# A change to a kernel

A Trainium2 kernel in raw Bass. Each change is traced through the code before it is run; then its result is given, and at the end why.

## The inputs

From the reference program:

~~~python
D_MODEL = 1024
BATCH = 1
SEQ = 256
DEPTH = 2
N_Q_HEADS = 8
N_KV_HEADS = 2
HEAD_DIM = 128
Q_GROUP = N_Q_HEADS // N_KV_HEADS
ATTN_WIDTH = N_Q_HEADS * HEAD_DIM
KV_WIDTH = N_KV_HEADS * HEAD_DIM
ROPE_AXIS_DIM = HEAD_DIM // 2
ROPE_THETA = 10000.0
GRID_W = 64
Q_BLOCK = 128
LRU_WIDTH = D_MODEL
LRU_BLOCKS = 8
LRU_BLOCK_W = LRU_WIDTH // LRU_BLOCKS
CONV_WIDTH = 4
CONV_PAD_LEFT = 2
CONV_PAD_RIGHT = 1
LRU_C = 8.0
N_BRANCHES = 2
IN_WIDTH = ATTN_WIDTH + 2 * KV_WIDTH + 2 * LRU_WIDTH + N_BRANCHES * D_MODEL
D_FF = 2816
N_EXPERTS = 8
TOP_K = 2
EXPERT_FF = 3584
N_DENSE = (DEPTH + 1) // 2
N_MOE = DEPTH // 2
N_MOD = 6
NORM_EPS = 1e-6
MEM_LEN = 256
MLA_HEADS = 6
MLA_NOPE = 64
MLA_ROPE = 32
MLA_V = 64
MLA_Q_RANK = 256
MLA_KV_RANK = 128
DIFF_HEADS = 6
DIFF_HD = 32
MOBA_HEADS = 4
MOBA_HD = 64
MOBA_BLOCK = 256
MOBA_TOPK = 3
MOBA_Q_CHUNK = 32
CROSS_HEADS = 4
CROSS_HD = D_MODEL // CROSS_HEADS
D_FF_2 = 4 * D_MODEL
EPS = 1e-6
NEG = -1e30
C_Q = MLA_Q_RANK
def setup_inputs(seed=0):
    out = dict(first_inputs(seed))
    for name, value in second_inputs(seed + 1).items():
        if name != "x":
            out[name + "_2"] = value
    return out
def setup_inputs(seed=0):
    import zlib
    import numpy as np
    out = dict(_drawn_inputs(seed))
    spreads = {}
    factors = {'q_norm_gain': 7.28,
     'k_norm_gain': 8.0,
     'lru_b_a': 8.0,
     'lru_b_x': 7.102,
     'router_b': 5.774,
     'attn_norm_2': 3.421,
     'mla_q_norm_2': 8.0,
     'mla_kv_norm_2': 8.0,
     'diff_lambda_q1_2': 3.888,
     'diff_lambda_k1_2': 8.0,
     'diff_sub_norm_2': 5.497,
     'cross_norm_2': 8.0,
     'mem_norm_2': 8.0,
     'final_norm_2': 2.878}
    for name, (base, spread) in spreads.items():
        noise = np.random.default_rng([zlib.crc32(name.encode()), seed]).standard_normal(out[name].shape)
        drawn = base * np.exp(spread * noise) if base else spread * noise
        out[name] = __import__('jax').numpy.asarray(drawn.astype(out[name].dtype))
    for name, factor in factors.items():
        out[name] = (out[name] * factor).astype(out[name].dtype)
    return out
~~~

## The kernel

This version passes the check below. Parts that the changes do not touch are left out, as marked.

~~~python
from contextlib import ExitStack
import math
import numpy as np
import concourse.bass as bass
from concourse import mybir
F32 = mybir.dt.float32
F32R = mybir.dt.float32r
I32 = mybir.dt.int32
ACT = mybir.ActivationFunctionType
ALU = mybir.AluOpType
X = mybir.AxisListType.X
P = 128
T = 256
TT = T // P
D = 1024
KD = D // P
# ... lines 17 to 24 left out
FF, EXPERTS, EFF = 2816, 8, 3584
# ... lines 26 to 29 left out
TURNS = EXPERTS + EXTRA
# ... lines 31 to 138 left out
    cut = events.index(("piece", 3 * 2 * GROUPS - 5, "up", GROUPS - 1, 1)) + 1
# ... lines 140 to 164 left out
class Tiles:
    def __init__(self):
        self.value, self.who, self.nth, self.bank, self.rotation = {}, {}, {}, {}, []
# ... lines 168 to 180 left out
        for l in range(L):
# ... lines 182 to 218 left out
            self.transposes("tr2", l)
            if l == 0:
                for kind, j in ffn_steps():
                    if (kind, j) == ("out", FT // 2 - 1):
                        for i in range(2 * TT - 1):
                            self.add(("ffn_out_part", i), "acc")
                    self.add(("ffn" if kind == "in" else "ffn_out", j), "dve" if kind == "in" else "acc")
# ... lines 226 to 231 stand in the diff
            self.add(("pa_first", l, 0), "acc")
            for t in range(TT):
                self.add(("pa", l, t), "act")
            self.add(("dqk_first", l, 0), "acc")
            for j in range(3):
# ... lines 237 to 253 left out
            self.add(memory_steps(l)[0], "acc")
# ... lines 255 to 335 left out
                self.add(memory_steps(l)[fill_at(s)[0]], "acc")
# ... lines 337 to 340 left out
    def add(self, key, who):
        self.value[key] = len(self.value) + 1
        self.who[key] = who
        if who != "acc":
            self.bank[key] = len(self.rotation)
            self.rotation.append(key)
            self.count[who] += 1
            self.nth[key] = self.count[who]
# ... lines 349 to 419 left out
        self.first_half, self.slot, self.ready, self.before = [], [], [], []
# ... lines 421 to 457 left out
    def add(self, key, last_read):
        self.items.append(key)
        self.last_read.append(last_read)
# ... lines 461 to 475 left out
def program(nc, I, out):
    plan, stream = Tiles(), Stream()
    with ExitStack() as ctx:
        sems = {}
        def sem(name):
            if name not in sems:
                sems[name] = ctx.enter_context(nc.semaphore(name))
            return sems[name]
# ... lines 484 to 491 left out
        ps = ctx.enter_context(nc.psum_tensor("ps", [P, 8, 512], F32))
# ... lines 493 to 498 left out
            def cut(self, *shape):
                n = int(np.prod(shape))
                v = arena[:, self.pos:self.pos + n]
                self.pos += n
                assert self.pos <= self.end, "the arena is full"
                if len(shape) == 1:
                    return v
                names = "abcd"[:len(shape)]
                return v.rearrange(f"p ({' '.join(names)}) -> p {' '.join(names)}",
                                   **dict(zip(names, shape)))
# ... lines 509 to 556 left out
        sg_at = one.pos
        one.cut(2 * KD * T + 3 * HALF_LINE)
        pp_at = one.pos
# ... lines 560 to 564 left out
        ones_row = Region(one.pos, P).cut(P)[0:1]
# ... lines 566 to 591 left out
        to_slots = Region(rope1_at, TT * P).cut(TT, P)
        to_tokens_at = expert.pos
        to_tokens = expert.cut(T)
        slot_index = expert.cut(P)
        y_at = expert.pos
        y_slots = expert.cut(D)
        y_hi_at = expert.pos
        weighted = Region(y_hi_at, TT * P).cut(TT, P)
        expert.cut(512)
        route_at = expert.pos
        silu_moe, hidden_moe = expert.cut(512), expert.cut(512)
        hi_at = expert.pos
# ... lines 604 to 614 left out
        before_me, all_ones = (Region(y_at + i * P, P).cut(P) for i in range(2))
        gain_row = Region(TT * D, D).cut(D)
        rpp = Region(y_at + 2 * TT * P, 512)
        rw = rpp.cut(KD, EXPERTS)
        rb = rpp.cut(EXPERTS)
        comb = Region(small_at, 22).cut(TT, TURNS)
        place = Region(small_at + 22, 24).cut(TT, TURNS + 1)
        rsm_at = Region(small_at + 46, 114)
        lg, eq, cum, w1, w2, top = (rsm_at.cut(TT, EXPERTS) for _ in range(6))
# ... lines 624 to 630 stand in the diff
        row_sum, row_index = rpp.cut(2 * TT), rsm_at.cut(2 * TT).bitcast(I32)
        of_turn = rpp.cut(2 * TT + 1, EXTRA, EXPERTS)
        of_turn_sum = rpp.cut(2 * TT + 1, EXTRA)
        two = Region(free_at, free_size)
        mask = two.cut(TT, T)
        dist = two.cut(TT, T)
        rope2 = two.cut(2, TT, ROPE // 2)
        inv_freq = two.cut(ROPE // 2)
        pipe_at = two.pos
# ... lines 640 to 644 left out
        cross_at = two.pos
# ... lines 646 to 718 left out
        value = plan.value
        ready = [sem(f"slot{h // 2}_{h % 2}_landed") for h in range(2 * RING_B)]
        pe_done = sem("pe_done")
        emptied = {"act": sem("act_emptied"), "dve": sem("dve_emptied")}
# ... lines 723 to 727 left out
        def bank(key):
            return ps[:, 4 + plan.bank[key] % 4, :]
        def acc(t, c):
            return ps[:, 2 * t + c, :]
        def wait_emptied(eng, key):
            eng.wait_ge(emptied[plan.who[key]], plan.nth[key])
        def full(eng, key):
            eng.wait_ge(pe_done, value[key])
# ... lines 736 to 833 left out
        def of_turn_at(first, per_turn, e, back=0):
# ... lines 835 to 891 left out
        def _(sp):
            for t in range(TT):
                sp.dma_start(x[:, t], I["x"][0, t * P:(t + 1) * P, :]).then_inc(sem(f"x_landed_{t}"), 16)
            def load(n):
                if stream.items[n][0] == "hold":
                    return
                if stream.before[n]:
                    sp.wait_ge(pe_done, max(value[stream.last_read[b]] for b in stream.before[n]))
                for dst, src in source(stream.items[n]):
                    sp.dma_start(dst, src).then_inc(ready[stream.first_half[n]], 16)
# ... lines 902 to 905 left out
            def load_turn(turn, expert, first):
                for i in range(per_turn):
                    n = stream.before_experts + i
                    s = stream.slot[n]
                    if not first:
                        before = stream.last_read[stream.before[n + per_turn][-1]]
                        sp.wait_ge(pe_done, (value[before] - turn_steps) + turn * turn_steps)
# ... lines 913 to 918 left out
                    elif stream.before[n]:
                        sp.wait_ge(pe_done, max(value[stream.last_read[b]] for b in stream.before[n]))
# ... lines 921 to 924 left out
                    dst, src = expert_source(what, expert, g, slot_mem(s))
                    sp.dma_start(dst, src).then_inc(ready[2 * s], 16)
# ... lines 927 to 942 left out
            sp.wait_ge(pe_done, value["moe_up", TURNS - 1, GROUPS - 1])
# ... lines 944 to 952 left out
        def _(pool):
            chain = [0]
            def link(ins):
                chain[0] += 1
                ins.then_inc(sem("pool_chain"), 1)
                pool.wait_ge(sem("pool_chain"), chain[0])
            def load(dst, src, name):
                pool.dma_start(dst, src).then_inc(sem(name), 16)
# ... lines 961 to 968 left out
            pool.wait_ge(pe_done, value["mr", 0, *FIRST_MODS[3]])
            for i, name in enumerate(("rope_cos", "rope_sin")):
                load(rope1[:, i], I[name].rearrange("(t p) f -> p t f", p=P), "rope1_landed")
            for l in range(L):
# ... lines 973 to 986 left out
                if l == 0:
                    pool.wait_ge(pe_done, value["yl", 0, 3])
# ... lines 989 to 997 left out
            pool.memset(all_ones, 1.0).then_inc(sem("route_constants"), 1)
# ... lines 999 to 1013 left out
            pool.wait_ge(pe_done, value["moe_down", TURNS - 1, GROUPS - 1])
            load(mem_nat, I["mem_2"][0].rearrange("(t p) d -> p t d", p=P), "mem_landed")
            pool.wait_ge(emptied["dve"], plan.nth["last_scatter", 2 * TT - 1])
# ... lines 1017 to 1038 left out
        def _(pe):
            freed_seen = {}
            def open_bank(key):
                n = plan.bank[key]
                if n >= 4:
                    before = plan.rotation[n - 4]
                    who, nth = plan.who[before], plan.nth[before]
                    if freed_seen.get(who, 0) < nth:
                        pe.wait_ge(emptied[who], nth)
                        freed_seen[who] = nth
                return bank(key)
            def done(mm):
                mm.then_inc(pe_done, 1)
# ... lines 1052 to 1061 left out
            def hT_ready(name, l):
                wait_emptied(pe, (name, l, 2))
                wait_emptied(pe, (name, l, 3))
# ... lines 1065 to 1067 left out
            def turn(name, l, src, sem_name, before):
# ... lines 1069 to 1108 left out
            def mix_weights(l, n):
                pe.wait_ge(sem("mix_rest_ready"), MIX_PIECES * l + n + 1)
                at, raw, rest, hi = mix_piece(l, n)
# ... lines 1112 to 1166 left out
            def weights_2(l, n):
                pe.wait_ge(sem("rest_ready_2"), N_2 * l + n + 1)
                at, raw, rest, hi = piece_2(l, n)
# ... lines 1170 to 1356 left out
            for l in range(L):
# ... lines 1358 to 1411 left out
                pe.wait_ge(sem("lru_split_ready"), l + 1)
                for c in range(2):
                    mix_T("yl", l, c, (lru_hi, lru_lo))
                modulation(l, 12)
                mix_out(l, (merged_hi, merged_lo))
                keep_busy(open_bank(("tr2", l, 0)), 8)
# ... lines 1418 to 1424 stand in the diff
                            mm = pe.matmul(acc(t, c), act[:, t * P:(t + 1) * P], w[:, m, c * 512:(c + 1) * 512],
                                           start=first, stop=last)
                    return mm
                if l == 0:
                    for n, (kind, j) in enumerate(steps_ffn):
# ... lines 1430 to 1462 left out
                                        for q in range(3):
                                            mm = out_part(t, c, m, q)
                                    if (t, c) != BY_TILE[-1]:
                                        done(mm)
                        done(mm)
# ... lines 1468 to 1487 stand in the diff
                who = plan.who[before]
                pe.wait_ge(emptied[who], (plan.nth[before] - turn_empties[who]) + e * turn_empties[who])
                return bank(key_of(1))
            def scatter(b, t, c, y_part):
                hot = to_tokens_hot[:, t * P:(t + 1) * P]
                pe.matmul(b, hot, y_part, start=True, stop=False)
                done(pe.matmul(b, hot, y_lo[:, c], start=False, stop=True))
            def first_gather():
                for half in range(2):
                    b = open_bank(("first_gather", half))
                    for i in range(4):
                        k = 4 * half + i
                        for t in range(TT):
                            mm = pe.matmul(b[:, i * P:(i + 1) * P], xn_moe[:, t, k * P:(k + 1) * P],
                                           to_slots[:, t], start=(t == 0), stop=(t == 1))
                    done(mm)
            def expert_part(events, e, back=0):
# ... lines 1505 to 1538 left out
                for kind, *at in events:
# ... lines 1540 to 1547 left out
                    elif kind == "turn":
                        g = at[0]
                        pe.wait_ge(emptied["dve"], nth_at(lambda i: ("moe_up", i, g), e, back))
# ... lines 1551 to 1568 left out
            def skipped(e):
                pe.wait_ge(pe_done, (value["moe_up", 0, GROUPS - 1] - turn_steps) + e * turn_steps)
                pe.sem_inc(pe_done, turn_steps)
            keep_busy(acc(0, 0), 2)
            pe.wait_ge(sem("to_slots_ready"), 1)
            first_gather()
            keep_busy(acc(1, 0), 7)
            for j in range(4):
                wait_emptied(pe, plan.rotation[plan.bank["first_gather", 0] + 1 - j])
# ... lines 1578 to 1580 left out
            pe.wait_ge(pe_done, value["moe_up", TURNS - 1, GROUPS - 1])
            pe.sem_inc(pe_done, 2)
# ... lines 1583 to 1593 left out
            for l in range(L):
# ... lines 1595 to 1644 left out
                for j in range(6):
                    b = open_bank(("tra", l, j))
                    src = qh if j < 3 else ka
# ... lines 1648 to 1746 left out
        def _(act):
            chain = [0]
            taken = [0]
            def link(ins):
                chain[0] += 1
                ins.then_inc(sem("act_chain"), 1)
                act.wait_ge(sem("act_chain"), chain[0])
            def empty(ins, key):
                taken[0] += 1
                assert plan.who[key] == "act" and plan.nth[key] == taken[0], key
                ins.then_inc(emptied["act"], 1)
# ... lines 1758 to 1794 left out
            def round_2(l, n):
                at, raw, rest, hi = piece_2(l, n)
                act.wait_ge(ready[stream.first_half[at]], stream.ready[at])
                act.wait_ge(pe_done, value[last_in_buffer_2(l, n)])
# ... lines 1799 to 1809 left out
            def copy_memory(l, step):
                key = memory_steps(l)[step]
                act.wait_ge(pe_done, value[key])
                if key[0] == "ck":
                    dst = ckT[:, 2 * key[2]:2 * key[2] + 2].rearrange("p i n -> p (i n)")
                else:
                    dst = cv[:, key[3], 0:512]
                f(dst, ps[:, step % 4, :], ACT.Copy).then_inc(sem("memory_copied"), 1)
            def attention(units, b, l, scale, beside=None):
                n = len(units)
                probs = probs1 if b == 1 else probs2
                for s in range(n + 3):
                    if beside and 2 <= s < 2 + KD:
                        beside(s - 2)
                    if s < n:
                        for half in range(2 if units[s][0] == "diff" else 1):
# ... lines 1826 to 1828 left out
                            if before in plan.probs_of and plan.probs_of[before][0:2] == (b, l):
                                act.wait_ge(pe_done, value[("PT", *plan.probs_of[before])])
                            src = scores2[k % 2] if b == 2 else bank(("S", b, l, s, half))
# ... lines 1832 to 1853 left out
                    if b == 2 and 0 <= s - 2 < n and s < n:
                        u = s - 2
                        src = full(act, ("PT", b, l, u))
                        k = plan.unit[b, l, u]
                        if u >= 2:
                            act.wait_ge(pe_done, value[out_key(b, l, u - 2)])
                        empty(f(probsT2[k % 2], src, ACT.Copy), ("PT", b, l, u))
            def load(dst, src, name):
                act.dma_start(dst, src).then_inc(sem(name), 16)
# ... lines 1863 to 1866 left out
            for l in range(L):
                for name, at, n in (("conv_w", CW, 32), ("conv_b", CB, 8), ("lru_b_a", BA, 16),
                                    ("lru_b_x", BX, 16), ("lru_lambda", LAM, 16)):
                    v = I[name][l]
                    src = (v.rearrange("(k p) -> k p", p=P) if len(v.shape) == 1
# ... lines 1872 to 1887 left out
            def copy_rows(key):
                nth = all_mods.index(key)
                b = full(act, ("mr", *key))
                if nth:
                    act.wait_ge(pe_done, value[("mf", *all_mods[nth - 1])])
# ... lines 1893 to 1901 left out
            for l in range(L):
                if l:
                    deviation_of_sum(xn, BY_TILE)
                def round_piece(n):
                    at, raw, rest, hi = mix_piece(l, n)
                    act.wait_ge(ready[stream.first_half[at]], stream.ready[at])
                    if n >= HI_MIX:
                        act.wait_ge(pe_done, value[mix_done_key(l, n - HI_MIX)])
# ... lines 1910 to 1945 left out
                act.wait_ge(emptied["act"], taken[0])
# ... lines 1947 to 1962 left out
                act.wait_ge(emptied["act"], taken[0])
# ... lines 1964 to 1968 left out
                def lru_gates(d):
# ... lines 1970 to 1977 left out
                    act.wait_ge(emptied["act"], taken[0])
# ... lines 1979 to 2014 left out
                act.wait_ge(pe_done, value["O", 1, l, HEADS - 1])
# ... lines 2016 to 2065 left out
                def round_weights(n):
                    items, halves = ffn_piece(n)
                    act.wait_ge(pe_done, ffn_value(n - 2) if n >= 2 else value["wo", 0, TT - 1] if n else value["yl", 0, 3])
# ... lines 2069 to 2073 left out
                def round_hidden(j):
                    act.wait_ge(emptied["dve"], plan.nth["ffn", j])
                    if j >= 4:
                        act.wait_ge(pe_done, value["ffn_out", (j - 4) // 2])
# ... lines 2078 to 2084 left out
                else:
                    for j in (0, 2):
# ... lines 2087 to 2092 left out
                        for n in (j, j + 1):
                            wait_emptied(act, ("tr2", l, n))
# ... lines 2095 to 2097 left out
                    for n, (kind, j) in enumerate(steps_ffn):
                        if n + 2 < len(steps_ffn):
                            round_weights(n + 2)
                        if kind == "in":
                            b = full(act, ("ffn", j))
                            if j >= 4:
                                act.wait_ge(emptied["dve"], plan.nth["ffn", j - 4])
# ... lines 2105 to 2110 left out
            f(gap[:, 4:8], gap[:, 0:4], ACT.Sigmoid).then_inc(sem("top_weights"), 1)
            scale, shift = modc[:, 1, 3 * KD:4 * KD], modc[:, 1, 2 * KD:3 * KD]
            def round_y(c, dst):
                act.wait_ge(sem("y_gated"), 2 * (TURNS - 1) + c + 1)
                f(dst, y_slots[:, c * 512:(c + 1) * 512], ACT.Copy).then_inc(sem("y_rounded"), 1)
            def evict_tokens(b, gathered):
                act.wait_ge(pe_done, gathered)
# ... lines 2118 to 2120 left out
                ins.then_inc(emptied["act"], 1)
# ... lines 2122 to 2124 left out
            def round_weights_of(p, e):
# ... lines 2126 to 2129 left out
                act.wait_ge(pe_done, piece_done(p - HI_BUFFERS, e))
                f(weights_hi[:, p % HI_BUFFERS], piece_cols(slot_mem(s), p), ACT.Copy)\
                    .then_inc(sem("moe_rounded"), 1)
            def round_last_hidden(e, half):
                if half == 0:
                    act.wait_ge(pe_done, step_at(lambda i: ("moe_T", i, GROUPS - 1), e, 1))
                else:
                    act.wait_ge(pe_done, step_at(lambda i: ("moe_down", i, GROUPS - 2), e, 1))
# ... lines 2138 to 2140 left out
            def expert_head(e):
                for kind, *at in moe_head:
                    if kind == "piece":
                        p, what, g, half = at
                        if (what, half) == ("gate", 1):
                            act.wait_ge(pe_done, step_at(lambda i: ("moe_gate", i, g), e))
                            if g:
                                act.wait_ge(emptied["dve"], nth_at(lambda i: ("moe_up", i, g - 1), e))
                            f(silu_moe, bank(("moe_gate", 0, g)), ACT.Silu).then_inc(emptied["act"], 1)
                        if p + HI_BUFFERS < n_pieces:
                            round_weights_of(p + HI_BUFFERS, e)
                    elif kind == "turn":
                        act.wait_ge(pe_done, step_at(lambda i: ("moe_T", i, at[0]), e))
                        f(hidden_split_moe[:, 0, :], acc(1, 1), ACT.Copy).then_inc(sem("hidden_moe_rounded"), 1)
                    else:
                        act.wait_ge(pe_done, step_at(lambda i: ("back", i), e))
                        f(to_tokens, acc(1, 0)[:, 0:T], ACT.Copy, accum_out=slot_weight)\
                            .then_inc(sem("to_tokens_ready"), 1)
            def expert_turn(e):
                round_weights_of(0, e)
                evict_tokens(bank(("gather", 1, 0)), step_at(lambda i: ("gather", i, 0), e))
                act.wait_ge(emptied["act"], nth_at(lambda i: ("gather", i, 0), e))
                round_tokens(0)
                round_weights_of(1, e)
                act.wait_ge(emptied["dve"], nth_at(lambda i: ("gather", i, 1), e))
# ... lines 2166 to 2172 left out
            def skipped(e):
                n = turn_empties["act"]
                act.wait_ge(emptied["act"], (plan.nth["moe_gate", 0, GROUPS - 1] - n) + e * n)
                act.sem_inc(emptied["act"], n)
# ... lines 2177 to 2184 left out
            act.wait_ge(emptied["act"], plan.nth["first_gather", 0])
            round_tokens(0)
            act.wait_ge(emptied["dve"], plan.nth["first_gather", 1])
# ... lines 2188 to 2210 left out
            for l in range(L):
# ... lines 2212 to 2222 left out
                act.wait_ge(emptied["act"], taken[0])
# ... lines 2224 to 2308 left out
                def round_weights(n):
# ... lines 2310 to 2312 left out
                    act.wait_ge(pe_done, piece_step(l, n - 2) if n >= 2 else value["S", 3, l, CROSS_H - 1, 0])
# ... lines 2314 to 2316 left out
                def round_hidden(j):
                    act.wait_ge(sem("squared"), n2 * l + j + 1)
                    if j >= 4:
                        act.wait_ge(pe_done, value["mlp_down", l, j - 4])
# ... lines 2321 to 2341 left out
        def _(dve):
            chain = [0]
            taken = [0]
            def link(ins):
                chain[0] += 1
                ins.then_inc(sem("dve_chain"), 1)
                dve.wait_ge(sem("dve_chain"), chain[0])
            def empty(ins, key):
                taken[0] += 1
                assert plan.who[key] == "dve" and plan.nth[key] == taken[0], (key, taken[0])
                ins.then_inc(emptied["dve"], 1)
            def tt(o, a, b, op):
                return dve.tensor_tensor(o, a, b, op)
            def ts(o, a, s1, op0, s2=None, op1=None):
                return dve.tensor_scalar(o, a, s1, s2, op0) if op1 is None else dve.tensor_scalar(o, a, s1, s2, op0, op1)
            def stt(o, a, s, b, op0, op1):
                return dve.scalar_tensor_tensor(out=o, in0=a, scalar=s, in1=b, op0=op0, op1=op1)
# ... lines 2359 to 2363 left out
            def norm_tile(t, src, dst, name):
                inverse_deviation(t)
                for a, z in ((0, D),) if t == 0 else ((0, 512), (512, D)):
                    ts(dst[:, t, a:z], src[:, t, a:z], rstd[:, t:t + 1], ALU.mult).then_inc(sem(name), 1)
# ... lines 2368 to 2381 left out
            def add_branch(order, step, gate, tmp, before_last, after):
                base = parts_added[0]
                parts_added[0] += len(order)
                for i, (t, c) in enumerate(order):
                    if i == len(order) - 1:
                        before_last()
                    dve.wait_ge(pe_done, step(t, c))
# ... lines 2389 to 2398 left out
            def add_and_norm(order, step, gate, tmp, dst, name):
                first, last = (lambda: norm_tile(0, x, dst, name)), (lambda: norm_tile(1, x, dst, name))
# ... lines 2401 to 2404 left out
            def attention(units, b, l):
                n = len(units)
                probs = probs1 if b == 1 else probs2
                for s in range(n + 3):
                    if s < n:
                        kind, h = units[s]
                        for half in range(2 if kind == "diff" else 1):
# ... lines 2412 to 2414 left out
                            if b == 2:
# ... lines 2416 to 2424 left out
                                dve.wait_ge(emptied["dve"], taken[0])
# ... lines 2426 to 2428 left out
                    if 0 <= s - 1 < n:
                        kind, h = units[s - 1]
                        halves = 2 if kind == "diff" else 1
                        for half in range(halves):
# ... lines 2433 to 2436 left out
                            else:
                                dve.wait_ge(emptied["act"], plan.nth[key])
# ... lines 2439 to 2453 left out
                    if 0 <= s - 2 < n and (b != 2 or s >= n):
                        u = s - 2
                        src = full(dve, ("PT", b, l, u))
                        if u >= 2:
                            dve.wait_ge(pe_done, value[out_key(b, l, u - 2)])
                        dst = (probsT1 if b == 1 else probsT2)[plan.unit[b, l, u] % 2]
# ... lines 2460 to 2483 left out
                    if b == 2 and s == DIFF_H + 3:
                        dve.wait_ge(emptied["dve"], taken[0])
# ... lines 2486 to 2498 left out
            def rest_2(l, n):
                at, raw, rest, hi = piece_2(l, n)
                dve.wait_ge(sem("rounded_2"), N_2 * l + n + 1)
                tt(rest, raw, hi.bitcast(F32), ALU.subtract).then_inc(sem("rest_ready_2"), 1)
# ... lines 2503 to 2513 left out
            def rest_of_heads(l, name, nth, a, z):
                dve.wait_ge(sem(name + "_rounded"), nth)
                tt(hT_lo[:, a:z], oT[:, a:z], oT_hi[:, a:z].bitcast(F32), ALU.subtract).then_inc(sem(name + "_split"), 1)
# ... lines 2517 to 2525 left out
            def copy_first_rows(i):
                dve.wait_ge(pe_done, value["mr", 0, *FIRST_MODS[i]])
# ... lines 2528 to 2530 left out
            dve.wait_ge(pe_done, value["vt",])
# ... lines 2532 to 2542 left out
            def mod_ready(name, l, at):
                src = bmT[:, l, 0:16] if at == 0 else bmT[:, l, 24:40]
                if (name, l) == ("mA", 0):
                    for i in range(4):
                        dve.wait_ge(pe_done, value["mc", 0, *FIRST_MODS[i]])
# ... lines 2548 to 2555 left out
            for l in range(L):
# ... lines 2557 to 2560 left out
                def rest_of_piece(n):
                    at, raw, rest, hi = mix_piece(l, n)
                    dve.wait_ge(sem("mix_rounded"), MIX_PIECES * l + n + 1)
                    tt(rest, raw, hi.bitcast(F32), ALU.subtract).then_inc(sem("mix_rest_ready"), 1)
                def rest_of_h(j):
                    dve.wait_ge(sem("hT_mix_rounded"), 4 * l + j + 1)
                    tt(hT_lo[:, 2 * j:2 * j + 2], hT[:, 2 * j:2 * j + 2], hT_hi[:, 2 * j:2 * j + 2].bitcast(F32),
                       ALU.subtract).then_inc(sem("hT_split_mix_ready"), 1)
# ... lines 2569 to 2599 left out
                def lru(d):
                    dve.wait_ge(sem("decay_ready"), 2 * l + d + 1)
                    stt(rg, rg, 1.0, tg, ALU.add, ALU.mult).then_inc(sem("one_minus_a2"), 1)
# ... lines 2603 to 2664 left out
                            dve.wait_ge(sem("dve_chain"), chain[0] - KD + k + 1 if tap == 2 else chain[0] - KD + k + 1)
# ... lines 2666 to 2673 left out
                for j in range(5):
                    b = full(dve, ("trq", l, j))
                    dst = qT[:, 2 * j:2 * j + 2] if j < 4 else kT
# ... lines 2677 to 2706 left out
                for c in range(2):
                    rest_of_piece(29 + 2 * c)
                    for j in range(2 * c, 2 * c + 2):
# ... lines 2710 to 2712 left out
                        dve.wait_ge(emptied["dve"], taken[0])
                        m = hT[:, 2 * j:2 * j + 2].rearrange("p i n -> p (i n)")
                        tt(m, m, tmpT[:, j % 2], ALU.add).then_inc(sem("merged_part"), 1)
                    for j in range(2 * c, 2 * c + 2):
                        dve.wait_ge(sem("merged_rounded"), 4 * l + j + 1)
                        tt(merged_lo[:, 2 * j:2 * j + 2], hT[:, 2 * j:2 * j + 2],
                           merged_hi[:, 2 * j:2 * j + 2].bitcast(F32), ALU.subtract)\
# ... lines 2720 to 2724 left out
                def rest_of_weights(n):
                    items, halves = ffn_piece(n)
                    for half in range(2):
                        dve.wait_ge(sem("rounded_ready"), 2 * n + half + 1)
                        tt(ffn_piece_part(n, 1, half, False), halves[half],
                           ffn_piece_part(n, 0, half, True), ALU.subtract).then_inc(sem("rest_ready"), 1)
                def rest_of_hidden(j):
                    dve.wait_ge(sem("ffn_hidden_rounded"), j + 1)
                    tt(hidden_split_ffn[:, 1, j % 4], hg[:, j % 4], hidden_split_ffn[:, 0, j % 4].bitcast(F32),
                       ALU.subtract).then_inc(sem("ffn_hidden_split_ready"), 1)
# ... lines 2735 to 2739 left out
                if l:
                    modulated("tr2", l, scale, shift, hT)
                else:
                    for j in (1, 3):
                        b = full(dve, ("tr2", l, j))
# ... lines 2745 to 2748 left out
                        empty(ins, ("tr2", l, j))
                        for n in (j - 1, j):
                            dve.wait_ge(sem("ffn_hT_rounded"), n + 1)
                            tt(hT_lo[:, 2 * n:2 * n + 2], hT[:, 2 * n:2 * n + 2],
                               hT_hi_ffn[:, 2 * n:2 * n + 2].bitcast(F32), ALU.subtract)\
# ... lines 2754 to 2756 left out
                    for n, (kind, j) in enumerate(steps_ffn):
                        if n + 2 < len(steps_ffn):
                            rest_of_weights(n + 2)
                        if kind == "in":
# ... lines 2761 to 2763 left out
                                dve.wait_ge(sem("ffn_hidden_split_ready"), j - 3)
                            empty(tt(hg[:, j % 4], silu_b[:, j % 4], b[:, T:2 * T], ALU.mult), ("ffn", j))
                            if j >= 1:
                                rest_of_hidden(j - 1)
                            if j == FT - 1:
# ... lines 2769 to 2799 stand in the diff
            dve.memset(slot_weight, 0.0)
            dve.memset(to_tokens, 0.0).then_inc(sem("to_tokens_ready"), 1)
            dve.wait_ge(sem("route_constants"), 3)
# ... lines 2803 to 2812 stand in the diff
            def find_slots(e):
# ... lines 2814 to 2820 stand in the diff
                for t in range(TT):
                    link(ts(w2[:, t], w2[:, t], gap[:, 4 + t:5 + t], ALU.mult))
                    link(stt(comb[:, t, 0:EXPERTS], w1[:, t], gap[:, 6 + t:7 + t], w2[:, t], ALU.mult, ALU.add))
            def rest_of_routing():
                link(ts(crowded, n_tokens, float(P), ALU.is_gt))
                link(dve.tensor_tensor_scan(nth_crowded, ones8, crowded, 0.0, ALU.mult, ALU.add))
                for i in range(EXTRA):
                    ins = stt(picked[:, i], nth_crowded, float(i + 1), crowded, ALU.is_equal, ALU.mult)
                link(ins)
                one_row = lambda v: v.unsqueeze(1).to_broadcast([P, EXTRA, EXPERTS])
                for t in range(TT):
                    tt(of_turn[:, t], picked, one_row(cum[:, t]), ALU.mult)
                    tt(of_turn[:, TT + t], picked, one_row(comb[:, t, 0:EXPERTS]), ALU.mult)
                link(tt(of_turn[:, 2 * TT], picked, one_row(slot_index[:, 0:EXPERTS]), ALU.mult))
# ... lines 2835 to 2837 left out
                for t in range(TT):
                    dve.tensor_copy(comb[:, t, EXPERTS:TURNS], of_turn_sum[:, TT + t])
                    ins = ts(place[:, t, EXPERTS:TURNS], of_turn_sum[:, t], float(P + 1), ALU.subtract)
# ... lines 2841 to 2843 left out
                link(stt(crowded, slot_index[:, 0:EXPERTS], -float(P), crowded, ALU.mult, ALU.add))
                link(ts(here, place[:, :, 0:EXPERTS], float(P), ALU.is_ge))
                link(tt(here, here, crowded.unsqueeze(1).to_broadcast([P, TT, EXPERTS]), ALU.mult))
                link(tt(here, here, place[:, :, 0:EXPERTS], ALU.add))
                link(stt(here, slot_index[:, 0:EXPERTS].unsqueeze(1).to_broadcast([P, TT, EXPERTS]), float(P), here,
                         ALU.mult, ALU.add))
                link(tt(l2, chosen, w1, ALU.subtract))
                link(tt(after, here, l2, ALU.mult))
                link(tt(here, here, w1, ALU.mult))
# ... lines 2853 to 2856 left out
            def gated_y(before):
                dve.wait_ge(pe_done, before)
                for c in range(2):
                    stt(y_slots[:, c * 512:(c + 1) * 512], acc(0, c), slot_weight,
                        gb[:, 1, c * 512:(c + 1) * 512], ALU.mult, ALU.mult).then_inc(sem("y_gated"), 1)
            def rest_of_y(c, rounded_part):
# ... lines 2863 to 2880 stand in the diff
                dve.wait_ge(sem("moe_rounded"), (p + 1) + e * n_pieces)
                tt(piece_cols(rest_mem(s), p), piece_cols(slot_mem(s), p),
                   weights_hi[:, p % HI_BUFFERS].bitcast(F32), ALU.subtract).then_inc(sem("moe_rest_ready"), 1)
            def rest_of_hidden(nth, a, z, e, back=0):
                dve.wait_ge(sem("hidden_moe_rounded"), of_turn_at(nth, GROUPS + 1, e, back))
                tt(hidden_split_moe[:, 1, a:z], acc(1, 1)[:, a:z], hidden_split_moe[:, 0, a:z].bitcast(F32),
                   ALU.subtract).then_inc(sem("hidden_moe_ready"), 1)
# ... lines 2888 to 2890 left out
            def expert_head(e, after_third_turn=None):
                for kind, *at in moe_head:
                    if kind == "piece":
                        p, what, g, half = at
                        if (what, half) == ("up", 1):
                            dve.wait_ge(pe_done, step_at(lambda i: ("moe_up", i, g), e))
                            dve.wait_ge(emptied["act"], nth_at(lambda i: ("moe_gate", i, g), e))
                            tt(hidden_moe, silu_moe, bank(("moe_up", 0, g)), ALU.mult).then_inc(emptied["dve"], 1)
                            if g == TURN_AT - 2:
                                dve.wait_ge(sem("to_slots_ready"), 1 + e)
                                for t in range(TT):
                                    ins = ts(weighted[:, t], to_slots[:, t], comb[:, t, bass.ds(e, 1)], ALU.mult)
                                ins.then_inc(sem("weighted_ready"), 1)
                                dve.wait_ge(sem("weighted_ready"), 1 + e)
                                find_slots(e + 1)
# ... lines 2906 to 2913 left out
            def expert_turn(e):
                rest_of_weights_of(0, e)
                rest_of_tokens(bank(("gather", 1, 1)), step_at(lambda i: ("gather", i, 1), e), e)
# ... lines 2917 to 2926 left out
            def skipped(e):
                n = turn_empties["dve"]
                dve.wait_ge(emptied["dve"], (plan.nth["moe_up", 0, GROUPS - 1] - n) + e * n)
                dve.sem_inc(emptied["dve"], n)
                dve.sem_inc(sem("moe_rest_ready"), n_pieces)
                dve.sem_inc(sem("hidden_moe_ready"), GROUPS + 1)
                dve.sem_inc(acc_emptied, 1)
                dve.sem_inc(sem("to_tokens_hot_ready"), 1)
                dve.sem_inc(sem("y_gated"), 2)
# ... lines 2936 to 2942 stand in the diff
            rest_of_weights_of(4, 0)
            expert_head(0, rest_of_routing)
            over_turns(dve, expert_turn, skipped)
            def add_stored():
                dve.wait_ge(sem("y_back"), 16 * 2 * TT)
                for t in range(TT):
# ... lines 2949 to 2953 left out
            taken[0] += TURNS * turn_empties["dve"] - 1
# ... lines 2955 to 2960 left out
            for t in range(TT):
# ... lines 2962 to 2965 left out
                dve.wait_ge(emptied["dve"], taken[0])
# ... lines 2967 to 2979 left out
            def second_block_tables():
# ... lines 2981 to 2983 left out
                for t in range(TT):
                    link(ts(dist[:, t], posk, posq[:, t:t + 1], ALU.subtract))
                    ins = stt(dist[:, t], dist[:, t], -1.0, dist[:, t], ALU.mult, ALU.max)
# ... lines 2987 to 2996 left out
                link(ts(ang[:, 1], ang[:, 1], magic, ALU.subtract))
                for c in (c1, c2, c3):
                    link(stt(ang[:, 0], ang[:, 1], -c, ang[:, 0], ALU.mult, ALU.add))
# ... lines 3000 to 3019 left out
            for l in range(L):
# ... lines 3021 to 3063 left out
                dve.wait_ge(emptied["dve"], taken[0])
# ... lines 3065 to 3097 left out
                dve.sem_inc(emptied["dve"], 2)
# ... lines 3099 to 3112 left out
                def rest_of_weights(n):
                    item, halves, number = piece(l, n)
                    for half in range(2):
                        dve.wait_ge(sem("rounded_ready"), 2 * number + half + 1)
                        tt(piece_part(number, 1, half, False), halves[half],
                           piece_part(number, 0, half, True), ALU.subtract).then_inc(sem("rest_ready"), 1)
                def rest_of_hidden(j):
                    dve.wait_ge(sem("hidden_rounded"), n2 * l + j + 1)
                    tt(hidden_split[:, 1, j % 4], squared[:, j % 2], hidden_split[:, 0, j % 4].bitcast(F32),
                       ALU.subtract).then_inc(sem("hidden_split_ready"), 1)
# ... lines 3123 to 3173 left out
~~~

## The check

Each version is built for the chip and then run in the instruction-level simulator with its race detector on. The run must end, and the outputs must be finite and agree with the reference within bounds. A version can fail by a data race, a semaphore race, a deadlock, NaN or inf, wrong values, a read of memory that it has not written, or a refusal by the build. The simulator fills memory that was never written with NaN and refuses most reads of bytes that still belong to an earlier tile.

## Change 1, to the kernel above

~~~diff
--- before.py
+++ after.py
@@ -226,6 +226,7 @@
             else:
                 self.add(("rt",), "dve")
                 self.add(("pos",), "dve")
+                self.add(("counts",), "acc")
                 self.experts()
         for l in range(L):
             self.transposes("tr3", l)
@@ -624,7 +625,8 @@
         gap = rsm_at.cut(EXPERTS)
         more = rsm_at.cut(EXTRA).bitcast(I32)
         expert_of = rsm_at.cut(EXTRA).bitcast(I32)
-        l2, top2, chosen = (rpp.cut(TT, EXPERTS) for _ in range(3))
+        l2, cum2, chosen = (rpp.cut(TT, EXPERTS) for _ in range(3))
+        nth_second = rpp.cut(TT)
         ones8, n_tokens, crowded, nth_crowded = (rpp.cut(EXPERTS) for _ in range(4))
         picked = rpp.cut(EXTRA, EXPERTS)
         row_of = rpp.cut(2, TT, EXPERTS)
@@ -1418,7 +1420,8 @@
                 turn("tr2", l, xn if l == 0 else xn_moe, "xn_ready", 3 * (2 * l + 1))
                 pe.wait_ge(acc_emptied, acc_uses[0])
                 keep_busy(acc(0, 0), 3 if l else 12)
-                hT_ready("tr2", l)
+                if l == 0:
+                    hT_ready("tr2", l)
                 def down(w, act, m, first, last):
                     for t in range(TT):
                         for c in range(2):
@@ -1468,20 +1471,22 @@
                     acc_uses[0] += 1
             pe.wait_ge(sem("router_landed"), 32)
             b = open_bank(("rt",))
-            for t in range(TT):
-                for k in range(KD):
+            for k in range(KD):
+                if k % 2 == 0:
+                    wait_emptied(pe, ("tr2", 1, k // 2))
+                for t in range(TT):
                     mm = pe.matmul(b[:, t * EXPERTS:(t + 1) * EXPERTS], hT[:, k, t * P:(t + 1) * P], rw[:, k, :],
-                                   start=(k == 0), stop=(k == KD - 1))
+                                   start=(k == t == 0), stop=(k == KD - 1 and t == TT - 1))
             done(mm)
             keep_busy(acc(0, 0), 9)
             pe.wait_ge(sem("route_constants"), 3)
             pe.wait_ge(sem("chosen_ready"), 1)
             b = open_bank(("pos",))
-            pe.matmul(b[:, 0:EXPERTS], before_me, chosen[:, 0], start=True, stop=True)
-            pe.matmul(b[:, EXPERTS:2 * EXPERTS], before_me, chosen[:, 1], start=True, stop=False)
-            pe.matmul(b[:, EXPERTS:2 * EXPERTS], all_ones, chosen[:, 0], start=False, stop=True)
-            pe.matmul(b[:, 2 * EXPERTS:3 * EXPERTS], all_ones, chosen[:, 0], start=True, stop=False)
-            done(pe.matmul(b[:, 2 * EXPERTS:3 * EXPERTS], all_ones, chosen[:, 1], start=False, stop=True))
+            pe.matmul(b[:, 0:2 * EXPERTS], before_me, chosen.rearrange("p t e -> p (t e)"), start=True, stop=False)
+            done(pe.matmul(b[:, EXPERTS:2 * EXPERTS], all_ones, chosen[:, 0], start=False, stop=True))
+            b = acc(1, 1)[:, 0:EXPERTS]
+            pe.matmul(b, all_ones, chosen[:, 0], start=True, stop=False)
+            done(pe.matmul(b, all_ones, chosen[:, 1], start=False, stop=True))
             base_acc = acc_uses[0]
             def open_at(key_of, e):
                 before = plan.rotation[plan.bank[key_of(1)] - 4]
@@ -2769,31 +2774,31 @@
                                 rest_of_hidden(j)
                     add_and_norm(BY_TILE, lambda t, c: value["ffn_out", FT // 2 - 1] if (t, c) == BY_TILE[-1]
                                  else value["ffn_out_part", 2 * t + c], gb[:, 1], tmp1, xn, "xn_ready")
+            link(dve.memset(ones8, 1.0))
             b = full(dve, ("rt",))
             dve.wait_ge(sem("router_landed"), 32)
+            empty(tt(lg, b[:, 0:TT * EXPERTS].rearrange("p (t e) -> p t e", t=TT),
+                     rb.unsqueeze(1).to_broadcast([P, TT, EXPERTS]), ALU.add), ("rt",))
+            dve.wait_ge(emptied["dve"], taken[0])
             for t in range(TT):
-                ins = tt(lg[:, t], b[:, t * EXPERTS:(t + 1) * EXPERTS], rb, ALU.add)
-            empty(ins, ("rt",))
-            dve.wait_ge(emptied["dve"], taken[0])
-            def first_of_largest(src, top8, dst):
-                for t in range(TT):
-                    ins = dve.max(top8[:, t], src[:, t])
-                link(ins)
-                for t in range(TT):
-                    ins = ts(eq[:, t], src[:, t], top8[:, t, 0:1], ALU.is_equal)
-                link(ins)
-                for t in range(TT):
-                    ins = dve.tensor_tensor_scan(cum[:, t], ones8, eq[:, t], 0.0, ALU.mult, ALU.add)
-                link(ins)
-                link(ts(cum, cum, 1.0, ALU.is_equal))
-                link(tt(dst, eq, cum, ALU.mult))
-            link(dve.memset(ones8, 1.0))
-            first_of_largest(lg, top, w1)
-            link(stt(l2, w1, -3e38, lg, ALU.mult, ALU.add))
-            first_of_largest(l2, top2, w2)
+                ins = dve.max(top[:, t], lg[:, t])
+            link(ins)
+            for t in range(TT):
+                ts(eq[:, t], lg[:, t], top[:, t, 0:1], ALU.is_equal)
+                ts(l2[:, t], lg[:, t], top[:, t, 1:2], ALU.is_equal)
+                ins = ts(nth_second[:, t:t + 1], top[:, t, 1:2], top[:, t, 0:1], ALU.is_equal, 1.0, ALU.add)
+            link(ins)
+            for t in range(TT):
+                dve.tensor_tensor_scan(cum[:, t], ones8, eq[:, t], 0.0, ALU.mult, ALU.add)
+                ins = dve.tensor_tensor_scan(cum2[:, t], ones8, l2[:, t], 0.0, ALU.mult, ALU.add)
+            link(ins)
+            stt(w1, cum, 1.0, eq, ALU.is_equal, ALU.mult)
+            for t in range(TT):
+                ins = stt(w2[:, t], cum2[:, t], nth_second[:, t:t + 1], l2[:, t], ALU.is_equal, ALU.mult)
+            link(ins)
             tt(chosen, w1, w2, ALU.add).then_inc(sem("chosen_ready"), 1)
             for t in range(TT):
-                ins = tt(gap[:, t:t + 1], top2[:, t, 0:1], top[:, t, 0:1], ALU.subtract)
+                ins = tt(gap[:, t:t + 1], top[:, t, 1:2], top[:, t, 0:1], ALU.subtract)
             link(ins)
             ts(gap[:, 2:4], gap[:, 0:2], -1.0, ALU.mult).then_inc(sem("top_gap"), 1)
             dve.memset(place, -1.0)
@@ -2803,10 +2808,14 @@
             link(dve.tensor_copy(slot_index, slot_index.bitcast(I32)))
             b = full(dve, ("pos",))
             pos = b[:, 0:2 * EXPERTS].rearrange("p (t e) -> p t e", t=TT)
-            dve.tensor_copy(n_tokens, b[:, 2 * EXPERTS:3 * EXPERTS])
             empty(stt(cum, pos, 1.0, chosen, ALU.add, ALU.mult), ("pos",))
             dve.wait_ge(emptied["dve"], taken[0])
+            for t in range(TT):
+                ins = ts(to_slots[:, t], slot_index, cum[:, t, 0:1], ALU.subtract, -1.0, ALU.is_equal)
+            ins.then_inc(sem("to_slots_ready"), 1)
             link(ts(place[:, :, 0:EXPERTS], cum, 1.0, ALU.subtract))
+            dve.wait_ge(pe_done, value["counts",])
+            link(dve.tensor_copy(n_tokens, acc(1, 1)[:, 0:EXPERTS]))
             def tokens_hot(e):
                 dve.wait_ge(sem("to_tokens_ready"), 1 + e)
                 ts(to_tokens_hot[:, :], to_tokens, 0.0, ALU.is_gt).then_inc(sem("to_tokens_hot_ready"), 1)
@@ -2814,7 +2823,6 @@
                 for t in range(TT):
                     ins = ts(to_slots[:, t], slot_index, place[:, t, bass.ds(e, 1)], ALU.is_equal)
                 ins.then_inc(sem("to_slots_ready"), 1)
-            find_slots(0)
             tokens_hot(0)
             def weigh_tokens():
                 dve.wait_ge(sem("top_weights"), 1)
@@ -2863,18 +2871,21 @@
                 dve.wait_ge(sem("y_rounded"), c + 1)
                 tt(y_lo[:, c], y_slots[:, c * 512:(c + 1) * 512], rounded_part.bitcast(F32), ALU.subtract)\
                     .then_inc(sem("y_split_ready"), 1)
-            def rest_of_tokens(b, gathered, e):
+            def rest_of_tokens(b, gathered, e, first=False):
                 def rest(half):
                     dve.wait_ge(sem("xg_rounded"), (half + 1) + e * 2)
                     tt(xg_lo[:, 4 * half:4 * half + 4, :], xg[:, 4 * half:4 * half + 4],
                        xg_hi[:, 4 * half:4 * half + 4, :].bitcast(F32), ALU.subtract).then_inc(sem("xg_split_ready"), 1)
+                if first:
+                    rest(0)
                 dve.wait_ge(pe_done, gathered)
                 for i in range(4):
                     k = 4 + i
                     ins = ts(xg[:, k], b[:, i * P:(i + 1) * P], scale[:, k:k + 1], ALU.mult,
                              shift[:, k:k + 1], ALU.add)
                 ins.then_inc(emptied["dve"], 1)
-                rest(0)
+                if not first:
+                    rest(0)
                 rest(1)
             def rest_of_weights_of(p, e):
                 s = stream.slot[piece_slot(p)]
@@ -2936,7 +2947,7 @@
             taken[0] += 1
             rest_of_weights_of(0, 0)
             weigh_tokens()
-            rest_of_tokens(bank(("first_gather", 1)), value["first_gather", 1], 0)
+            rest_of_tokens(bank(("first_gather", 1)), value["first_gather", 1], 0, first=True)
             for p in range(1, 4):
                 rest_of_weights_of(p, 0)
             dve.sem_inc(acc_emptied, 1)
~~~

### Trace

1. Hunks in order.
- a. `Tiles`: new key `("counts",)`, kind `"acc"`, after `("pos",)`; it shifts later `value` numbers by 1 and takes no rotation bank.
- b. `top2` becomes `cum2`; `nth_second = rpp.cut(TT)` is new.
- c. PE: `hT_ready("tr2", l)` only for `l == 0`.
- d. PE router: `k` outermost, `wait_emptied(pe, ("tr2", 1, k // 2))`, one `start`; bank `rt`.
- e. PE `pos`: two matmuls into bank `pos`; the counts go to `acc(1, 1)[:, 0:EXPERTS]` (bank 3), with a second `done`.
- f. DVE top-2 rewritten: `lg`, `top`, `eq`, `l2`, `nth_second`, `cum`, `cum2`, `w1`, `w2`, `gap`.
- g. DVE: `to_slots` built from `cum`; `n_tokens` copied later, from bank 3; `find_slots(0)` removed.
- h. `rest_of_tokens(..., first=True)` runs `rest(0)` before the `pe_done` wait.

2. Space in `rpp` (512 words). `place` is 24 words = `TT * (TURNS + 1)`, so TURNS = 11 and EXTRA = 3. Printed cuts: `rw` 64, `rb` 8, three of 16 = 48, `nth_second` 2, four of 8 = 32, `picked` 24, `row_of` 32, `row_sum` 4, `of_turn` 5·3·8 = 120, `of_turn_sum` 15. The sum is 349. The definitions of `here` and `after` are not printed; the growth is 2 words, with 163 words above the printed sum.

3. `pe_done` count. One key is added, and hunk e has two `done` where there was one. `value["counts",]` = `value["pos",]` + 1, in the order the PE issues them. The counts match.

4. Does the router read `hT` before it is written? k = 0, 2, 4, 6 wait on `("tr2", 1, 0)` to `("tr2", 1, 3)`. Piece j covers `hT[:, 2*j:2*j+2]`, as the layer-0 lines with `2 * n:2 * n + 2` show. The removed `hT_ready` waited on pieces 2 and 3; the new loop waits on all four, each before its first reader. The body of `modulated` is left out.

5. Router accumulation with one `start`. k = 0, t = 0 has `start=True` and writes columns 0:8. The Trainium skill, PSUM — Partial Sum Buffer, states that a first matmul clears the written-bits of the whole bank on the quadrants it writes, and a later one overwrites where the bit is clear and adds where it is set. k = 0, t = 1 finds columns 8:16 clear and overwrites; k = 1 to 7 add in both ranges. The columns are disjoint and all 128 partitions are written, so both sums come out whole.

6. `pos` bank. The first matmul writes columns 0:16 from `chosen` viewed as [128, 16]; the second adds `all_ones` times `chosen[:, 0]` onto 8:16, where the bits are set. The result equals the old one.

7. PE write of bank 3. Earlier readers of the `acc` banks are covered by `pe.wait_ge(acc_emptied, acc_uses[0])` after `turn("tr2", ...)`. `keep_busy(acc(0, 0), 9)` is bank 0, and `pos` is one of banks 4 to 7, which the DVE reads meanwhile. No shared bank there.

8. DVE top-2, neighbour by neighbour. `max` reads `lg` after `dve.wait_ge(emptied["dve"], taken[0])`. `eq`, `l2`, `nth_second` are written after `link`, the scans after the next `link`; `ones8` is linked at the top. `w1` has no link of its own, but `link(ins)` sits on the last `w2` instruction, later on the same FIFO queue, and `chosen` follows that wait; the passing loops aside, two DVE instructions lie between `w1` and its reader. From `max` on, all operands are SBUF and start at partition 0, and the scalars read from SBUF are fp32 [128, 1].

9. Values. No tie: `nth_second` = 0 + 1 = 1, so `w2` is the first element equal to `top[:, t, 1]`. Tie at the top: `nth_second` = 2, `l2` equals `eq`, `w2` picks the second occurrence. `gap` = second minus largest, as before. For `to_slots`: (slot − cum) == −1 means slot == cum − 1 = `place[:, t, 0]`, which is what `find_slots(0)` compared. `to_slots_ready` still gets one increment at this point. `slot_index` is linked before, `cum` waited by `emptied["dve"]`.

10. The moved read of `n_tokens`. It follows `dve.wait_ge(pe_done, value["counts",])`, so the write comes before the read. Who writes bank 3 next, and does that writer wait for this read? The ACT line `act.wait_ge(pe_done, step_at(lambda i: ("moe_T", i, at[0]), e))` followed by a copy of `acc(1, 1)` shows that the `"turn"` step of the PE writes `acc(1, 1)` in expert 0.

11. PE path to that write: `keep_busy(acc(0, 0), 2)`, `pe.wait_ge(sem("to_slots_ready"), 1)`, `first_gather()`, `keep_busy(acc(1, 0), 7)`. `to_slots_ready` fires before the copy, so it does not cover it. `first_gather` uses rotation banks 4 to 7 and `acc(1, 0)` is bank 2 (`2 * t + c`), so none of these touches bank 3; the body of `keep_busy` is left out. The `"turn"` branch opens with `pe.wait_ge(emptied["dve"], nth_at(lambda i: ("moe_up", i, g), e, back))`. That increment comes from `tt(hidden_moe, silu_moe, bank(("moe_up", 0, g)), ...)` in the DVE `expert_head`, which the DVE issues only after `link(dve.tensor_copy(n_tokens, ...))` has waited on `dve_chain` for the copy to complete. The copy is therefore ordered before the first `"turn"` write.

12. Other readers of bank 3 at the time of the copy: the ACT copy of `acc(1, 1)` waits on `moe_T`, which follows step 11. `n_tokens` is next read in `rest_of_routing`, after the link. The old `pos` read and `n_tokens` read shared one `empty`; the `pos` count in `taken` is unchanged.

13. Can the early `rest(0)` deadlock? With e = 0 it waits `xg_rounded >= 1`. ACT runs `act.wait_ge(emptied["act"], plan.nth["first_gather", 0])`, then `round_tokens(0)`, and only afterwards `act.wait_ge(emptied["dve"], plan.nth["first_gather", 1])`. Half 0 needs the PE gather 0 only, which needs `to_slots_ready` and `open_bank` on an entry four back, already emptied. `weigh_tokens` waits `top_weights`, which ACT issues earlier. `rest(0)` touches `xg[:, 0:4]`, the eviction `xg[:, 4:8]`. No cycle forms. ACT lines 2177 to 2184 and the body of `round_tokens` are left out.

14. Weighing. No fault follows from the printed lines. The riskiest new access is the DVE read of `acc(1, 1)[:, 0:EXPERTS]`, closed before by the wait on `value["counts",]` and after by its `link` together with the `emptied["dve"]` wait of the `"turn"` branch. Remaining doubt lies in the interleaved router group with a single `start` and `stop`, and in the unprinted PE lines. The version is expected to pass.

Verdict before the run: it passes the check (chance of passing: 80 in 100).

### Result

The version passed the check.

## Why change 1 passed

A near version failed with a data race:

~~~text
PsumBankConflict: PSUM bank conflict (core 0): DVE READ(ps) and the earlier PE WRITE(ps) both use PSUM bank 6, partitions 0-31, and nothing orders them: the earlier instruction is PE instruction #4781 and engine DVE is only synchronized with PE instructions through #4779.
Prior Instruction I-6366 :  PE Matmult out=[dt.float32@ps_set+3088:[[4096, 128], [1, 8]]] in=[dt.float32@arena_set+18480:[[32720, 128], [1, 8]], dt.float32@arena_set+17984:[[32720, 128], [1, 128]]] start_tensor_calc=False stop_tensor_calc=True tile_size=(128, 128) tile_position=(0, 0)  update:S[pe_done]++1
[cut]
~~~

From that version to this one:

~~~diff
--- before.py
+++ after.py
@@ -1485,6 +1485,7 @@
             pe.matmul(b[:, 0:2 * EXPERTS], before_me, chosen.rearrange("p t e -> p (t e)"), start=True, stop=False)
             done(pe.matmul(b[:, EXPERTS:2 * EXPERTS], all_ones, chosen[:, 0], start=False, stop=True))
-            pe.matmul(b[:, 2 * EXPERTS:3 * EXPERTS], all_ones, chosen[:, 0], start=True, stop=False)
-            done(pe.matmul(b[:, 2 * EXPERTS:3 * EXPERTS], all_ones, chosen[:, 1], start=False, stop=True))
+            b = acc(1, 1)[:, 0:EXPERTS]
+            pe.matmul(b, all_ones, chosen[:, 0], start=True, stop=False)
+            done(pe.matmul(b, all_ones, chosen[:, 1], start=False, stop=True))
             base_acc = acc_uses[0]
             def open_at(key_of, e):
@@ -2808,5 +2809,6 @@
             b = full(dve, ("pos",))
             pos = b[:, 0:2 * EXPERTS].rearrange("p (t e) -> p t e", t=TT)
-            link(stt(cum, pos, 1.0, chosen, ALU.add, ALU.mult))
+            empty(stt(cum, pos, 1.0, chosen, ALU.add, ALU.mult), ("pos",))
+            dve.wait_ge(emptied["dve"], taken[0])
             for t in range(TT):
                 ins = ts(to_slots[:, t], slot_index, cum[:, t, 0:1], ALU.subtract, -1.0, ALU.is_equal)
@@ -2814,6 +2816,5 @@
             link(ts(place[:, :, 0:EXPERTS], cum, 1.0, ALU.subtract))
             dve.wait_ge(pe_done, value["counts",])
-            empty(dve.tensor_copy(n_tokens, b[:, 2 * EXPERTS:3 * EXPERTS]), ("pos",))
-            dve.wait_ge(emptied["dve"], taken[0])
+            link(dve.tensor_copy(n_tokens, acc(1, 1)[:, 0:EXPERTS]))
             def tokens_hot(e):
                 dve.wait_ge(sem("to_tokens_ready"), 1 + e)
~~~

The weak place is the split of the routing result into two PE steps, `("pos",)` and `("counts",)`. The DVE starts on `pos` after `full(dve, ("pos",))`, one `pe_done` increment before the count matmuls end. The Trainium skill, PSUM — Partial Sum Buffer, states that a TensorE write and a VectorE read in the same bank and quadrant collide even on disjoint columns.

The line that keeps it right is `b = acc(1, 1)[:, 0:EXPERTS]`. It sends the counts to bank 3 (`2 * t + c`), while `pos` lies in banks 4 to 7. The copy into `n_tokens` follows `dve.wait_ge(pe_done, value["counts",])`.

The near version wrote the counts to `b[:, 2 * EXPERTS:3 * EXPERTS]` of the `pos` bank. Its message names the write: `ps_set+3088` is 6·512 + 16, so bank 6, columns 16:24, with `stop_tensor_calc=True` and a `pe_done` increment. That is the last count matmul, #4781. The DVE was synchronized only through #4779, two earlier, the `done` of `pos`. The read is cut from the message; the only DVE read of that bank between `full(dve, ("pos",))` and the wait on `value["counts",]` is `stt(cum, pos, 1.0, chosen, ALU.add, ALU.mult)` on columns 0:16. The kernel before the change also held the counts in that bank, but its single `done` sat on the last count matmul, so the DVE waited for all five. Behaviour on a chip is not run.

The trace in hindsight. Step 7 decided it: it set the new PE write in bank 3 against the DVE read of `pos` in banks 4 to 7 and found no shared bank. Steps 3, 10 and 11 closed the count and both sides of the `n_tokens` copy. The sum 349 and the margin 163 recount. Steps resting on left-out lines: 2 (`here`, `after`), 4 (`modulated`, the pieces of `hT` in layer 1), 7 (where `acc_emptied` is raised), 11 (`keep_busy`, the order inside `"turn"`), 13 (`round_tokens`, and its claim that the rotation entry four back of `("first_gather", 0)` is already emptied: `transposes` and `experts` are left out, so neither that entry nor its engine is shown). The pass settles, for the simulator, the single-`start` router group and the unprinted PE lines.

To carry over. When a change adds an earlier `done` so that a reader starts on part of a PSUM result, check which bank the remaining matmuls write: where nothing orders them against the read, they must lie in another bank (or at least another quadrant) than the one being read, since disjoint columns of one bank and quadrant still collide.
